# A change to a kernel

A Trainium2 kernel in raw Bass. Each change is traced through the code before it is run; then its result is given, and at the end why.

## The inputs

From the reference program:

~~~python
D_MODEL = 1024
BATCH = 1
SEQ = 256
DEPTH = 2
CTX_LEN = 256
GRID_W = 64
N_EVEN = (DEPTH + 1) // 2
N_ODD = DEPTH // 2
DEEPNORM_ALPHA = (2.0 * DEPTH) ** 0.25
DEEPNORM_BETA = (8.0 * DEPTH) ** -0.25
LN_EPS = 1e-5
RMS_EPS = 1e-6
N_MOD = 9
D_FF = 2816
MACARON_WEIGHT = 0.5
GDN_HEADS = 4
GDN_HEAD_DIM = 128
GDN_WIDTH = GDN_HEADS * GDN_HEAD_DIM
GDN_CONV = 5
GDN_CHUNK = 64
CONV_CH = D_MODEL // 2
CONV_WIDTH = 31
EVEN_SPLITS = (3 * GDN_WIDTH, 4 * GDN_WIDTH, 4 * GDN_WIDTH + 4 * GDN_HEADS)
EVEN_IN = 4 * GDN_WIDTH + 4 * GDN_HEADS + 2 * CONV_CH
EVEN_OUT = GDN_WIDTH + CONV_CH
ATT_HEADS = 8
ATT_KV_HEADS = 2
ATT_GROUP = ATT_HEADS // ATT_KV_HEADS
ATT_HEAD_DIM = 128
ATT_BLOCK = 128
ROPE_THETA = 10000.0
ODD_IN = (ATT_HEADS + 2 * ATT_KV_HEADS) * ATT_HEAD_DIM
ODD_OUT = ATT_HEADS * ATT_HEAD_DIM
HEAD_DIM = 64
A_HEADS = 8
B_HEADS = 8
M_HEADS = 4
M_HEAD_DIM = 128
BRANCH_WIDTH = 512
N_BRANCH = 3
MOBA_BLOCK = 256
MOBA_TOPK = 3
IDX_HEADS = 8
IDX_DIM = 64
def setup_inputs(seed=0):
    out = dict(first_inputs(seed))
    for name, value in second_inputs(seed + 1).items():
        if name != "x":
            out[name + "_2"] = value
    return out
def setup_inputs(seed=0):
    import zlib
    import numpy as np
    out = dict(_drawn_inputs(seed))
    spreads = {}
    factors = {'ctx': 4.92,
     'ada_b': 4.662,
     'gdn_a_log': 4.968,
     'gdn_dt_bias': 3.319,
     'gdn_out_norm': 8.0,
     'cf_dw_bias': 8.0,
     'cf_ln_g': 8.0,
     'cf_ln_b': 8.0,
     'attn_q_norm': 8.0,
     'attn_k_norm': 8.0,
     'norm_g_2': 4.277,
     'mem_norm_g_2': 8.0,
     'final_g_2': 2.722}
    for name, (base, spread) in spreads.items():
        noise = np.random.default_rng([zlib.crc32(name.encode()), seed]).standard_normal(out[name].shape)
        drawn = base * np.exp(spread * noise) if base else spread * noise
        out[name] = __import__('jax').numpy.asarray(drawn.astype(out[name].dtype))
    for name, factor in factors.items():
        out[name] = (out[name] * factor).astype(out[name].dtype)
    return out
~~~

## The kernel

This version passes the check below. Parts that the changes do not touch are left out, as marked.

~~~python
from contextlib import ExitStack
import numpy as np
import concourse.bass as bass
from concourse import mybir
F32 = mybir.dt.float32
F32R = mybir.dt.float32r
ALU = mybir.AluOpType
ACTF = mybir.ActivationFunctionType
AXX = mybir.AxisListType.X
MUL, ADD, SUB = ALU.mult, ALU.add, ALU.subtract
D, T, L = 1024, 512, 256
KD = D // 128
# ... lines 13 to 27 left out
def param_list():
# ... lines 29 to 39 left out
    for l in range(2):
# ... lines 41 to 45 left out
        add(f"mnorm2_{l}", 8, lambda a, l=l: cols(a["mem_norm_g_2"][l]))
# ... lines 47 to 102 left out
    C, S, R = np.ones((128, L)), np.zeros((128, L)), np.zeros((128, 128))
# ... lines 104 to 140 left out
    def sig(self, *key, by=None, also=None, n=1):
        name = by or SEMAPHORE.get(key[0], key[0])
        self.total[name] = self.total.get(name, 0) + n
        for k in (key, also):
            if k:
                self.at[k] = (name, self.total[name])
        return self.sems.get(name), n
    def done(self, *key):
        name, value = self.at[key] if self.sems else (None, 0)
        return self.sems.get(name), value
# ... lines 151 to 159 left out
    def wait_ge(self, sem, value):
        if sem is not None and self.seen.get(sem.name, 0) < value:
            self.seen[sem.name] = value
            self.eng.wait_ge(sem, value)
    def all(self, steps, done):
        for key in steps:
            self.wait_ge(*done(*key))
class Rot:
    def __init__(self, bufs):
        self.bufs, self.free, self.i = bufs, [[] for _ in bufs], -1
# ... lines 170 to 172 left out
        free, self.free[self.i] = self.free[self.i], None
        return self.bufs[self.i], free, self.i
    def give(self, i, *steps):
        self.free[i] = list(steps)
def halves(n):
    return [(0, 0, 256), (1, 256, 512)] if n == T else [(0, 0, n)]
def build(nc, nch, W, PRM, CST, XT, MT, OUT, stage="all"):
    ctx = ExitStack()
    with ctx:
# ... lines 182 to 185 left out
        X = sb("X", KD * T)
# ... lines 187 to 197 left out
        arow = sb("arow", 1024)
# ... lines 199 to 205 left out
        def P(name, a=0, b=None):
            t, o, w = at[name]
            return t[:, o + a:o + (w if b is None else b)]
# ... lines 209 to 221 left out
        MX = [X[:, k * T + 256:(k + 1) * T] for k in range(KD)]
        XM = [(R(k * T, T), R((KD + k) * T, T)) for k in range(KD)]
        wk = [work[:, 512 * i:512 * i + 512] for i in range(9)]
        accS, accQ, w_mean, w_rstd = wk[5:9]
# ... lines 226 to 236 left out
        R1, R2 = accS, B(20720, 512)
# ... lines 238 to 240 left out
        S = [B(18672 + d * 512, 512) for d in range(2)]
# ... lines 242 to 244 left out
        lane = [[(B(LN0 + d * 1024, 256), B(LN0 + d * 1024 + 256, 512), accQ[:, 0:256] if d else B(LN0 + 768, 256)) for d in range(2)],
                [(w_[:, 0:256], arow[:, 512 * d:512 * d + 512], w_[:, 256:512]) for d, w_ in enumerate((w_mean, w_rstd))]]
# ... lines 247 to 262 left out
        sig, done = signals.sig, signals.done
        tiles, side, ends, kinds, split_halves, split_at = [], [], set(), [], [], {}
        CUT = ("cut",)
        def order():
# ... lines 267 to 272 left out
            arows = Rot([arow[:, 0:512], arow[:, 512:1024]])
            gens, later, trickle, fillers, lower = [], [], [], [], []
            def new():
                pos["n"] += 1
                return pos["n"]
# ... lines 278 to 371 left out
            def by_token(key, name, idx, c0, w, xs, src, out, need, between=None):
# ... lines 373 to 378 left out
                for i in range(len(xs)):
                    yield "evacuate", key + (i,), out[i], both[i][0][:, 0:w], [key] + need
                    banks.give(both[i][2], ("evac",) + key + (i,))
                return [("evac",) + key + (i,) for i in range(len(xs))]
            def dual(raw, hi, lo, need, eng="pool"):
                u = new()
                yield "dual", u, raw, hi, lo, need, eng
                if eng == "pool":
                    pos["pool_before"] = ("dlo", u)
                return "dlo", u
            def spread(n, col, need):
                b, free, bi = banks.get()
                u = new()
                yield "spread", u, b, col, n, need + free
                return b, ("spread", u), bi
            def columns(n, squares):
                b, free, bi = banks.get()
                col, cfree, ci = cols_.get()
                u = new()
                yield "colsum", u, b, squares, n, free
                return u, b, bi, col, cfree, ci
            def root(n, c, scale, eps):
                u, b, bi, col, cfree, ci = c
                nb = n // 128
                yield "root", u, col[:, 0:nb], sums_in(b, nb), scale, eps, [("colsum", u)] + cfree
# ... lines 404 to 410 left out
            class Sums:
# ... lines 412 to 415 left out
                def acc(self, eng, dst, src, copy, need):
                    u = new()
# ... lines 418 to 421 left out
                def add(self, ap, need, last=False):
                    sq, free, i = sqs.get()
                    sq = sq[:, 0:self.n]
                    u = new()
# ... lines 426 to 432 left out
                    if not self.both and self.count % 2 == 0:
                        self.p = yield from self.acc("dve", accS, sq, self.count == 2, [("sq", u)] + self.p)
                        sqs.give(i, *self.p)
                        return
                    if self.both:
                        self.s = yield from self.acc(eng, accS, ap, first, need + self.s)
                    self.q = yield from self.acc(eng, accQ, sq, first, [("sq", u)] + self.q)
                    sqs.give(i, *self.q)
                def mean(self, count, eps):
                    n, nb = self.n, self.n // 128
                    bs, sfree, si = banks.get()
                    us = new()
                    yield "colsum", us, bs, [(accS, self.s)] + self.last, n, sfree
                    c = yield from columns(n, [(accQ, self.q)] + self.last_sq)
                    sqs.give(self.sq_at, ("colsum", c[0]))
                    u, b, bi, col, cfree, ci = c
                    pos["colsum"] = ("colsum", u)
# ... lines 450 to 455 left out
                def finish(self, count, eps, fills=(0, 0, 0), between=None):
                    n, nb = self.n, self.n // 128
                    if not self.both:
                        yield from fill(fills[0])
                        c = yield from columns(n, [(accQ, self.q), (accS, self.p)] + self.last_sq)
                        sqs.give(self.sq_at, ("colsum", c[0]))
                        pos["colsum"] = ("colsum", c[0])
# ... lines 463 to 480 left out
            def first_groups(ms, parts):
                G, Bc = (sm(16).rearrange("p (m s) -> p m s", s=2) for _ in range(2))
                def turn(e, row, ri):
# ... lines 484 to 486 left out
                    arows.give(ri, ("ada_t", 0, e))
# ... lines 488 to 493 left out
                def parted(k):
                    m, mi = split.pop(k)
                    t = yield from dual(m, *XM[k], [("first_mod", k)], "dve")
# ... lines 497 to 503 left out
                row, rfree, ri = arows.get()
                for e in range(2):
                    if e:
                        before, row, rfree, ri = (row, ri), *arows.get()
# ... lines 508 to 523 left out
                parts += [one_by_one(k, turn(1, row, ri) if k == 3 else ()) for k in range(2, KD)]
# ... lines 525 to 591 left out
            def norm_cols(g, b, l, i_shift, i_scale):
                G, Bc = (sm(16).rearrange("p (m s) -> p m s", s=2) for _ in range(2))
                u = new()
# ... lines 595 to 597 left out
            def gate_cols(l, i, half):
                gt = sm(16).rearrange("p (m s) -> p m s", s=2)
                u = new()
# ... lines 601 to 603 left out
            def residual(key, bank, bi, k, n, gate, sums, xneed):
                u = new()
                yield "residual", u, k, n, bank, gate[0], [key, gate[1]], xneed
                banks.give(bi, ("res_x", u))
                def squares():
                    return sums.add(Xt[k][:, 0:n], [("res_x", u)], k == KD - 1)
# ... lines 610 to 613 left out
            class Norm:
                def __init__(self, n, keep, g, b, nxt):
                    self.n, self.keep, self.g, self.b, self.nxt, self.u = n, keep, g, b, nxt, new()
# ... lines 617 to 620 left out
                def chain(self, sums):
                    self.need = sums.q
                    self.mean, self.r = yield from sums.finish(D, "eps5")
                def tile(self, k):
# ... lines 625 to 634 left out
                    t = yield from dual(m[:, 0:n], XM[k][0][:, 0:n], XM[k][1][:, 0:n], self.read[k])
# ... lines 636 to 649 left out
            def next_norm(n, keep, sums, g, b, nxt):
                norm = Norm(n, keep, g, b, nxt)
                yield from norm.chain(sums)
                return norm.xs, norm
            class Squares:
                def __init__(self, n, eps):
                    self.n, self.u = n, new()
# ... lines 657 to 661 left out
                def finish(self, count, eps, fills=(0, 0, 0), between=None):
                    c = "whole", self.b, self.bi, self.col, self.cfree, self.ci
                    pos["colsum"] = ("colsum", "whole")
# ... lines 665 to 671 left out
            def layer_norm(n, sums, g, b):
                pos["pool"] = True
                c, mean = yield from sums.mean(D, "eps5")
                u, col = c[0], c[3]
                yield "ln_sub", u, 0, n, mean[0], [mean[1]] + sums.q
# ... lines 677 to 679 left out
                for k in range(1, KD):
                    yield "ln_sub", u, k, n, mean[0], [mean[1]] + sums.q
# ... lines 682 to 699 left out
            def ffn(f, n, xs, ms, ln, nxt, early=(), late=(), free=(), parts=()):
# ... lines 701 to 720 left out
                for m in range(KF):
# ... lines 722 to 734 left out
                    h = yield from dual(t[:, 0:n], H[m][0], H[m][1], [("glu", f, m)])
# ... lines 736 to 749 left out
                sums = Sums(n, need=[pos["colsum"]] if "colsum" in pos else [])
                srcm = []
                for k in range(KD):
                    if f == 3 and k < 4:
                        yield from scaled_later(1, MN1, [("mem_v", 0)], (2 * k, 2 * k + 1), srcm)
                    b, bi = yield from linear(("down", f, k), tile_of("ffn_w_down", (l, j), 128 * k), [(H[m][0], H[m][1], [hs[m]]) for m in range(KF)], n)
                    yield from residual(("down", f, k), b, bi, k, n, gate, sums, xs[k])
                pos["auto"] = None
                yield from drain()
                if not nxt:
                    fillers.append(keys_between(1, srcm, [("attn_out", KD - 1)]))
                    return (yield from layer_norm(n, sums, *ln))
                nxt = yield from norm_cols(*nxt)
                return (yield from next_norm(n, T if f < 2 else L, sums, *ln, nxt))
# ... lines 764 to 775 left out
            def conformer_norm(freed, srcs, spread_banks):
                sums = Sums(T, need=freed + [("qe", 3, 1)])
                for m in range(4):
                    yield from sums.add(CF[m], [("conformer", 30, m)], m == 3)
                    yield CUT
                bs, sfree, si = banks.get()
                us = new()
                yield "colsum", us, bs, [(accS, sums.s)] + sums.last, T, sfree
                u, b, bi, col, cfree, ci = yield from columns(T, [(accQ, sums.q)] + sums.last_sq)
                sqs.give(sums.sq_at, ("colsum", u))
                pos["cf_sums"] = ("colsum", u)
# ... lines 787 to 796 left out
                r, rkey, ri = yield from spread(T, col[:, 8:12], [("inv", "cf")])
                cols_.give(ci, rkey)
                yield CUT
                def norm(m):
                    yield "conformer_norm", m, mean, mkey, r, rkey
                def silu(m):
                    w, free, i = tmps.get()
                    yield "conformer_silu", m, w, free
                    t = yield from dual(w, CM[m][0], CM[m][1], [("cf_silu", m), ("qe", 3, 1)])
# ... lines 806 to 814 left out
                spread_banks[:] = [mi, ri]
                yield "sqrt_table",
            def l2norm(m):
                sq, free, i = sqs.get()
                u = new()
                yield "square", u, sq, QK[m], [("qkv", m)] + free
                def stats_():
                    c = yield from columns(T, [(sq, [("sq", u)])])
                    sqs.give(i, ("colsum", c[0]))
                    yield from root(T, c, *((128.0, "eps128") if m < 4 else (1.0, "eps6")))
                    def product():
                        r, key, ri = yield from root_spread(T, c)
                        yield "qk_unit", m, r, key
                        banks.give(ri, ("qk", m))
                    later.append(product)
                later.append(stats_)
            def even_mixer(xs, ms):
                f0 = [("down", 0, KD - 1), pos["colsum"]]
                CP = Rot([two(B(26864 + i * 520, 520)) for i in range(2)])
                yield "pads", CP.bufs, f0
# ... lines 835 to 839 left out
                yield "gates_in", bab, f0
# ... lines 841 to 859 left out
                def conv_silu():
                    while silu:
                        m, ac, ai = silu.pop()
                        yield "conv_silu", m, ac, (QK + V)[m], f0
# ... lines 864 to 875 left out
                def z_of(m):
                    b, bi = yield from linear(("z", m), tile_of("even_w_in", (0,), 1536 + 128 * m), src, T)
                    yield "z_silu", m, b, f0
                    banks.give(bi, ("sz", m))
                taken = [[f0, f0], [f0, f0]]
# ... lines 881 to 947 left out
                def ending(h):
                    for d in range(2):
                        yield "scale_u", h, d
# ... lines 951 to 981 left out
                for h in range(4):
                    side = sides(h)
                    for lv in (2, 4, 8, 16, 32):
                        for d in range(2):
                            b, free, bi = banks.get()
                            yield "level_p", h, d, lv, b, free
# ... lines 988 to 990 left out
                        for d in range(2):
                            b, free, bi = banks.get()
                            yield "level_u", h, d, lv, b, free
# ... lines 994 to 1020 left out
                def head_norm(ts):
                    for t in ts:
# ... lines 1023 to 1025 left out
                        yield "head_sums", t, sq, hcol[:, 4 * t:4 * t + 4], hfree
# ... lines 1027 to 1029 left out
                    yield "head_inverse", ts, hcol[:, 4 * ts[0]:4 * ts[0] + 8]
                    for t in ts:
                        yield "head_scale", t, hcol[:, 4 * t:4 * t + 4], ts
                    yield CUT
                def own(s):
                    both = [banks.get() for _ in range(2)]
                    yield "scan_own", s, both[0][0], both[1][0], both[0][1] + both[1][1]
# ... lines 1037 to 1041 left out
                cln, early = conformer_norm(fs, srcs, spread_banks), None
                scan_banks, taken_banks = [], {}
                aside = Rot([arow[:, 0:512], arow[:, 512:1024]])
                for s in range(8):
                    bw = [banks.get() for _ in range(2)] if s else []
                    scan_banks[:] = [x[2] for x in bw]
                    for d, (bank, free, bi) in enumerate(bw):
                        yield "scan_v", s, d, bank, free
                    if s == 1:
                        yield from cstep(1, True)
                    if s < 7:
                        kt, ki = keys
                        for d in range(2):
                            b, free, bi = banks.get()
                            yield "scan_s", s, d, b, free, kt
# ... lines 1057 to 1060 left out
                    for d, (bank, free, bi) in enumerate(bw):
# ... lines 1062 to 1065 left out
                        yield "scan_out", s, d, bank, c in seen, ot if apart else None, ofree + fs if apart else [], pos["pool_before"]
# ... lines 1067 to 1087 left out
                def heads(k):
# ... lines 1089 to 1093 left out
                    if 3 <= k < 7:
# ... lines 1095 to 1097 left out
                        r, rfree, ri = tmps.get()
                        yield "head_out", h, r, b, rfree
                        banks.give(bi, ("ho", h))
                        t = yield from dual(r, HM[h][0], HM[h][1], [("ho", h)] + fm, "dve")
                        tmps.give(ri, t)
# ... lines 1103 to 1106 left out
                sums = Sums(T, need=fm + [pos["cf_sums"]])
# ... lines 1108 to 1115 left out
                for k in range(KD):
# ... lines 1117 to 1120 left out
                    yield from residual(("out", k), b, bi, k, T, gate, sums, xs[k])
                nxt = yield from norm_cols("ln_g01", "ln_b01", 0, 6, 7)
                return (yield from next_norm(T, T, sums, "ln_g01", "ln_b01", nxt))
            def attend(items, PB, PT):
                def scores(its):
                    entries, res = [], []
                    for it in its:
# ... lines 1128 to 1130 left out
                        u = new()
                        entries.append((u, it, b, free, p, pfree, st, sfree))
                        res.append((it, (u, p, pi), bi, si))
                    yield "scores", entries
# ... lines 1135 to 1138 left out
                    def exponents():
                        yield "softmax", entries
# ... lines 1141 to 1161 left out
                def values_two(first, second):
                    pair = [(it, u, pt) for it, (u, pt, _) in (first, second)]
                    b, free, bi = banks.get()
                    u = new()
# ... lines 1166 to 1175 left out
                while a or c or n < len(slots):
# ... lines 1177 to 1185 left out
                    if n < len(slots) and slots[n]:
                        exponents = yield from scores(slots[n])
                    n += 1
                    yield CUT
            def rope(raw, need, names, out, ofree, release, u=None):
                u = u or new()
                def now():
                    b, free, bi = banks.get()
                    t, tfree, ti = tmps.get()
                    yield "rope", u, b, free, raw, need, names, t, tfree, out, ofree
                    banks.give(bi, ("rope_s", u))
                    tmps.give(ti, ("rope", u))
                    release(("rope", u))
                later.append(now)
                return "rope", u
            def tiles_at(a, n=4, w=256):
# ... lines 1202 to 1223 stand in the diff
                banks.give(bi, ("evac", "km", l, m))
            def keys_between(l, srcm, need):
                for m in range(4):
                    bank, free, bi = banks.get()
                    for k, (hi, lo, xneed) in enumerate(srcm):
                        tile = yield from take(tile_of("w_mem_kv_2", (l,), 128 * m)(k))
                        yield "linear", ("mem_k", l, m), bank, free, k, KD, tile, (hi, lo), xneed, L
                        if k % 2 and k < KD - 1:
                            yield CUT
                    yield "evacuate", ("km", l, m), KM[l][m], bank[:, 0:L], [("mem_k", l, m)] + need
                    banks.give(bi, ("evac", "km", l, m))
                    yield CUT
            def memory_values(l, srcm, need, between=None):
                return (yield from by_token(("mem_v", l), "w_mem_kv_2", (l,), 512, 512, [(0, 128), (128, 256)], srcm, VM, need, between))
            def odd_mixer(xs, ms):
                first, first_q, second = yield from side_by_side(
                    [("attn_in", m) for m in (8, 0, 9)], [tile_of("attn_w_in", (0,), 128 * m) for m in (8, 0, 9)], [(*XM[k], ms.m[k]) for k in range(KD)], (T, L, T), ms.between)
                yield from run_later()
                f0 = [("down", 2, KD - 1), pos["colsum"]]
                Q = [B(8192 + h * 256, 256) for h in range(8)]
                K = [B(10240 + h * 512, 512) for h in range(2)]
                VK = [B(11264 + k * 256, 256) for k in range(4)]
                QS, root_of = [sm(2) for _ in range(8)], {}
                O = [(R(12288 + h * 256, 256), R(14336 + h * 256, 256)) for h in range(8)]
                PB = Rot([B(16384 + i * 512, 512) for i in range(3)])
# ... lines 1249 to 1255 stand in the diff
                                                    [(XM[k][0][:, 0:n], XM[k][1][:, 0:n], ms.m[k]) for k in range(KD)], n))
                    sq, free, i = sqs.get()
                    u = new()
                    yield "square", u, sq[:, 0:n], b[:, 0:n], [("attn_in", m)] + free
                    u2 = f"head{m}"
                    if m < 8:
                        raw, wfree, wi_ = raws.get()
                        yield "head_gain", u2, raw[:, 0:n], b[:, 0:n], g, [("attn_in", m)] + wfree + f0
                        if bi is not None:
                            banks.give(bi, ("sq", u), ("hu", u2))
                        later.append(lambda: query_roots(m, n, sq, i, u))
                        rope(raw, [("hu", u2)], ("rotT", "ropeC", "ropeS"), dst, f0, lambda t: raws.give(wi_, t), u2)
                        return
                    def stats_():
                        c = yield from columns(n, [(sq, [("sq", u)])])
                        sqs.give(i, ("colsum", c[0]))
                        yield from root(n, c, 1.0 / 128, "eps6")
                        later.append(lambda: product(c))
                    def product(c):
                        b2, key, i2 = yield from root_spread(n, c)
                        r, rfree, ri = tmps.get()
                        raw, wfree, wi_ = raws.get()
                        yield "head_unit", u2, n, r[:, 0:n], b2[:, 0:n], [key] + rfree, raw[:, 0:n], b[:, 0:n], g, wfree + f0
# ... lines 1279 to 1281 left out
                        tmps.give(ri, ("hu", u2))
                        rest = []
                        if n > L:
                            yield "head_rest", u2, dst[:, L:n], raw[:, L:n], f0
                            rest = [("hrest", u2)]
                        rope(raw, [("hu", u2)], ("rotT", "ropeC", "ropeS"), dst, f0, lambda t: raws.give(wi_, t, *rest), u2)
                    later.append(stats_)
                def query_roots(m, n, sq, i, u):
                    c, b, bi, col, cfree, ci = yield from columns(n, [(sq, [("sq", u)])])
                    sqs.give(i, ("colsum", c))
                    yield "root", c, col[:, 0:2], sums_in(b, 2), 1.0, "eps128", [("colsum", c)] + cfree
# ... lines 1293 to 1297 left out
                sums = Sums(L, both=False, need=f0)
                xs4 = [(i * 128, i * 128 + 128) for i in range(4)]
                srcv = [(*XM[k], ms.m[k]) for k in range(KD)]
                yield from headnorm(9, T, "kn", K[1], second)
                def between(k):
                    if k in (1, 3, 5):
                        yield from run_later()
                    if k == 1:
                        yield from headnorm(0, 256, "qn", Q[0], first_q)
                    if k >= 2:
                        for i in ((0, 1, 2), (3, 4), (5, 6), (7,), (), ())[k - 2]:
# ... lines 1309 to 1317 stand in the diff
                            def sink(o, t, h=h, i=i):
                                hi, lo = (x[:, i * 128:(i + 1) * 128] for x in O[h])
                                tO[h, i] = yield from dual(o, hi, lo, [t], "dve")
                                return tO[h, i]
                            g = h // 4
                            yield {"spans": [(0, 512)], "q": [Q[h][:, i * 128:(i + 1) * 128]], "k": K[g], "need": [("rope", f"head{h}"), ("rope", f"head{8 + g}"), ("hrest", f"head{8 + g}")],
                                   "scale": (QS[h][:, i:i + 1], lambda h=h: root_of[h]), "mask": None, "v": [VK[k][:, g * 128:(g + 1) * 128] for k in range(4)],
                                   "vneed": tV, "rows": slice(0, 128), "sink": sink}
                tO = {}
                gens.append(attend(zip(items()), PB, PT))
# ... lines 1328 to 1335 stand in the diff
                    if h < 8:
                        yield from headnorm(h, 256, "qn", Q[h])
                        yield from pump()
                yield from flush()
# ... lines 1340 to 1346 stand in the diff
                    b, bi = yield from linear(("attn_out", k), tile_of("attn_w_out", (0,), 128 * k), srcs, L)
                    yield from residual(("attn_out", k), b, bi, k, L, gate, sums, xs[k])
                nxt = yield from norm_cols("ln_g11", "ln_b11", 1, 6, 7)
                return (yield from next_norm(L, L, sums, "ln_g11", "ln_b11", nxt))
            def odd_values(xs4, src, VK, need, between):
                both = [banks.get() for _ in range(4)]
                for k in range(KD):
                    yield from between(k)
                    tile = yield from take([("attn_w_in", (0,), 128 * k, 128, 1280, 256, 0)], 256)
                    yield "by_token", ("attn_v",), [b[0][:, 0:256] for b in both], sum((b[1] for b in both), []), k, tile, xs4, src[k]
                yield from flush()
                for i in range(4):
                    yield "evacuate", ("attn_v", i), VK[i], both[i][0][:, 0:256], [("attn_v",)] + need
                    banks.give(both[i][2], ("evac", "attn_v", i))
                return [("evac", "attn_v", i) for i in range(4)]
            def second_block(xs, tsum):
# ... lines 1363 to 1375 left out
                for l in range(2):
                    fl = [("w_out", 0, KD - 1)] if l else [("down", 3, KD - 1), pos["colsum"]]
                    f_mn = [("mem_v", 1)] if l else [("mem_k", 1, 3)]
                    if l:
                        fillers.append(memory_values(l, srcm, fl, lambda: iter((CUT,))))
# ... lines 1381 to 1386 left out
                    def rms_tile(k):
                        r, key, ri = r_of
                        if k < KD:
                            t_, free, i = tmps.get()
                            yield "rms_scale", l, k, t_[:, 0:L], r[:, 0:L], [key] + free
                            t = yield from dual(t_[:, 0:L], *HH[k], [("rms", l, k)] + fl)
                            tmps.give(i, t)
                            src[k][2].append(t)
                            if k == KD - 1:
                                banks.give(ri, ("rms", l, KD - 1))
# ... lines 1397 to 1404 left out
                    tKM = [("evac", "km", l, m) for m in range(4)]
                    tVM = [("evac", "mem_v", l, i) for i in range(2)]
                    def proj(piece, m):
                        return linear(("proj", l, piece, m), tile_of("w_in_2", (l,), OFF2[piece] + 128 * m), src, L)
                    def roped(key, b, bi, dst, need):
                        raw, free, i = sqs.get()
                        yield "evacuate", key, raw[:, 0:L], b[:, 0:L], [key] + free
                        banks.give(bi, ("evac",) + key)
                        return rope(raw, [("evac",) + key], ("prT", "prC", "prS"), dst, need, lambda t: sqs.give(i, t))
# ... lines 1414 to 1441 left out
                    yield "evacuate", ("index_weights", l), wt[0:8, 0:L], b[0:8, 0:L], [("wi_mm", l)] + wfree
                    banks.give(bi, ("evac", "index_weights", l))
# ... lines 1444 to 1451 left out
                    def index():
                        yield "index_start", l, IDX, fl
                        for m in range(4):
# ... lines 1455 to 1459 left out
                            for h, q, k, (b, free, bi), (rl, rfree, ri) in heads:
                                banks.give(bi, ("relu", l, h))
                                tmps.give(ri, ("idx", l, h))
# ... lines 1463 to 1469 left out
                    def branch_heads(Q, tQ, K, tK, V, tV, G, tG, Y, tY, mask, mneed):
                        for h in range(8):
                            rows_ = slice(64 * (h % 2), 64 * (h % 2) + 64)
                            m = h // 2
                            def sink(o, t, m=m):
                                w, free, i = tmps.get()
                                u = new()
                                yield "gate_out", u, w[:, 0:L], o, G[m], [t, tG[m]] + free
                                def parts():
                                    x = yield from dual(w[:, 0:L], *Y[m], [("gate_out", u)] + fl + f_mn, "dve")
# ... lines 1480 to 1511 left out
                    def memory_heads():
                        for h in range(4):
                            def sink(o, t, h=h):
                                w, free, i = tmps.get()
                                u = new()
                                yield "gate_out", u, w[:, 0:L], o, GM[h], [t, tGM[h]] + free
                                x = yield from dual(w[:, 0:L], *YM[h], [("gate_out", u)] + fl + f_mn)
# ... lines 1519 to 1540 left out
                    t_mg, srcm = [], []
                    fmg = [tY[0][-1], tY[1][-1], tY[2][-1]]
                    for m in range(KD):
# ... lines 1544 to 1551 left out
                        def parts(m=m, acc=acc, ai=ai):
                            x = yield from dual(acc, *MG[m], [("merge", l, m, 2)] + fmg)
# ... lines 1554 to 1557 left out
                    tsum = Sums(L, both=False, need=[pos["colsum"]])
                    yield "sqrt_table",
                    for k in range(KD):
                        if l == 0 and k < 4:
                            yield from scaled_later(1, MN1, [("branch", 0, KD - 1, 2)], (2 * k, 2 * k + 1), srcm)
# ... lines 1563 to 1571 left out
                r, key, ri = yield from tsum.finish(D, "eps6")
# ... lines 1573 to 1592 left out
        for _ in order():
# ... lines 1594 to 1654 left out
        def tensor_program(pe, w):
# ... lines 1656 to 1726 left out
            def colsum(u, b, squares, n, free):
# ... lines 1728 to 1733 left out
                ins.then_inc(*sig("colsum", u))
# ... lines 1735 to 1740 left out
            def square_sum(u, k, b, sq, n, need, free):
# ... lines 1742 to 1746 left out
                ins.then_inc(*sig("square_sum", u, k, also=("colsum", "whole") if k == KD - 1 else None))
# ... lines 1748 to 1822 left out
            def level_p(h, d, lv, b, free):
# ... lines 1824 to 1832 left out
            def level_u(h, d, lv, b, free):
# ... lines 1834 to 1863 left out
            def scan_v(s, d, bank, free):
# ... lines 1865 to 1873 left out
            def scan_s(s, d, b, free, kt):
# ... lines 1875 to 1882 left out
            def scan_own(s, b0, b1, free):
# ... lines 1884 to 1902 left out
            def scores(entries):
# ... lines 1904 to 1907 left out
                for i, (s0, s1) in enumerate(spans):
                    for u, it, b, *_ in entries:
                        ins = pe.matmul(b[:, s0:s1], it["q"][i], it["k"][:, 0:s1 - s0], start=True, stop=True)
                        if i == len(spans) - 1:
                            ins.then_inc(*sig("scores", u))
# ... lines 1913 to 1954 left out
            def index_turn(l, wt, b, free, fl):
                w.wait_ge(*done("evac", "index_weights", l))
# ... lines 1957 to 1969 left out
            run({f.__name__: f for f in (
                tables, linear, linear_hi, linear_lo, by_token, ada, ada_raw, ada_turn, colsum, square_sum, warm, spread, gate_columns, tail_columns, turn_kv,
                gram, gate_rows, unit_turn, decays, level_p, level_u, u_values, w_keys, scan_v, scan_s, scan_own, head_turn,
                scores, probs_turn, values, values_two, rope, index_weights, index_turn, index_heads)})
        def scalar_program(act, w):
# ... lines 1975 to 1996 left out
            def dual(u, raw, hi, lo, need, eng):
                w.all(need, done)
                act.activation(hi, raw, ACTF.Copy).then_inc(*sig("dhi", u))
            def evacuate(key, out, b, need):
                w.all(need, done)
                act.activation(out, b, ACTF.Copy).then_inc(*sig("evac", *key))
# ... lines 2003 to 2046 left out
            def gates_in(bab, f0):
                w.wait_ge(*done("ab"))
                w.all(f0, done)
# ... lines 2050 to 2060 left out
            def conv_silu(m, ac, dst, f0):
                w.wait_ge(*done("conv", m))
                w.all(f0, done)
# ... lines 2064 to 2068 left out
            def z_silu(m, b, f0):
                w.wait_ge(*done("z", m))
                w.all(f0, done)
# ... lines 2072 to 2118 left out
            def scan_out(s, d, bank, again, apart, free, before):
# ... lines 2120 to 2150 left out
            def head_unit(u, n, r, b2, need, raw, b, g, wfree):
                w.all(need, done)
                act.activation(r, b2, ACTF.Copy).then_inc(*sig("hu_r", u))
            def softmax(entries):
# ... lines 2155 to 2171 left out
            def index_heads(l, heads, need, IDX):
                for h, q, k, (b, free, bi), (rl, rfree, ri) in heads:
# ... lines 2174 to 2176 left out
            run({f.__name__: f for f in (
                tables, start, ada_load, cond_load, cond_silu, split_hi, dual, evacuate, ada_row, square, root, deviation, sqrt_table, first_scale, glu, ln_mod, ln_shift, ln_update,
                gates_in, gates_exp, gates_ratio, short_conv, conv_silu, conv_glu, z_silu, tail_columns, turn_kv, decay, unit_turn, decays, q_copy,
                u_values, w_keys, tail_keys, scan_out, head_squares, conformer_silu, head_root, head_gain, head_unit, softmax, probs_turn, gated, index_heads)})
        def vector_program(dve, w):
# ... lines 2182 to 2190 left out
            def start():
# ... lines 2192 to 2195 left out
                dve.memset(arow[:, :], 0.0).then_inc(*sig("arow_0"))
# ... lines 2197 to 2209 left out
            def dual(u, raw, hi, lo, need, eng):
                if eng == "dve":
                    w.wait_ge(*done("dhi", u))
                    dve.tensor_tensor(lo, raw, hi, SUB).then_inc(*sig("dlo", u, by="dlo_dve"))
# ... lines 2214 to 2240 left out
            def moments(u, us, bs, b, col, nb, count, cfree):
                m, v = col[:, 0:nb], col[:, 4:4 + nb]
                w.wait_ge(*done("colsum", us))
# ... lines 2244 to 2248 left out
                w.wait_ge(*done("colsum", u))
# ... lines 2250 to 2313 left out
            def gates_in(bab, f0):
                w.wait_ge(*done("ab"))
                w.all(f0, done)
# ... lines 2317 to 2421 left out
            def level_p(h, d, lv, b, free):
# ... lines 2423 to 2427 left out
            def level_u(h, d, lv, b, free):
# ... lines 2429 to 2432 left out
            def scale_u(h, d):
# ... lines 2434 to 2439 left out
            def scan_v(s, d, bank, free):
# ... lines 2441 to 2444 left out
            def scan_s(s, d, b, free, kt):
# ... lines 2446 to 2456 left out
            def scan_out(s, d, bank, again, apart, free, before):
# ... lines 2458 to 2466 left out
            def scan_own(s, b0, b1, free):
# ... lines 2468 to 2474 left out
            def conformer_norm(m, mean, mkey, r, rkey):
# ... lines 2476 to 2480 left out
            def head_sums(t, sq, col, need):
# ... lines 2482 to 2484 left out
            def head_inverse(ts, col):
                w.wait_ge(*done("hsd", ts[0]))
                dve.reciprocal(col, col).then_inc(*sig("hinv", ts[0]))
            def head_scale(t, col, ts):
                w.wait_ge(*done("hinv", ts[0]))
                o4 = o_tok[t].rearrange("p (h n) -> p h n", h=4)
                dve.tensor_tensor(o4, o4, col.unsqueeze(2).broadcast_to([128, 4, 128]), MUL).then_inc(*sig("hscale", t))
            def head_out(h, r, b, need):
                w.wait_ge(*done("hturn", h))
                w.all(need, done)
                w.wait_ge(*done("sz", h))
                r4, b4, z4 = (x.rearrange("p (t q i) -> p t q i", q=2, i=64) for x in (r, b, SZ[h]))
# ... lines 2497 to 2509 stand in the diff
                dve.scalar_tensor_tensor(raw, b, P(g), r, MUL, MUL).then_inc(*sig("hu", u))
            def scores(entries):
                for u, it, b, free, p, pfree, st, sfree in entries:
                    src, n, spans = b, len(it["q"]), it["spans"]
                    w.wait_ge(*done("scores", u))
                    w.all(sfree, done)
                    if it["mask"]:
                        mask, need = it["mask"]
                        w.all(pfree, done)
                        w.all(need, done)
                        dve.tensor_tensor(p[:, 0:384], b[:, 0:384], mask, ADD).then_inc(*sig("masked", u))
# ... lines 2521 to 2533 left out
            def softmax(entries):
# ... lines 2535 to 2556 left out
            def index_heads(l, heads, need, IDX):
                w.wait_ge(*done("wi", l))
                for h, q, k, (b, free, bi), (rl, rfree, ri) in heads:
# ... lines 2560 to 2595 left out
                w.wait_ge(*done("merge", l, m, n - 1))
                dve.tensor_tensor(acc, acc, t, ADD).then_inc(*sig("merge", l, m, n))
            def add_x(l, k, b):
                x = Xt[k][:, 0:L]
                w.wait_ge(*done("w_out", l, k))
                dve.tensor_tensor(x, x, b, ADD).then_inc(*sig("x2", l, k))
            def final(k, r, key):
                x = Xt[k][:, 0:L]
                w.wait_ge(*done(*key))
                dve.scalar_tensor_tensor(x, x, P("fin_g", k, k + 1), r, MUL, MUL).then_inc(*sig("final", k))
            run({f.__name__: f for f in (
# ... lines 2607 to 2613 stand in the diff
                w.wait_ge(*done("prm"))
                w.wait_ge(*done("cst"))
            def split_lo(h, use):
                if use and split_at[h] % 2:
                    w.wait_ge(*done("hi", h))
                    pool.tensor_tensor(lo_half(h), raw_half(h), hi_half(h), SUB).then_inc(*sig("lo", h, by="lo_pool"))
            def dual(u, raw, hi, lo, need, eng):
                if eng == "pool":
                    w.wait_ge(*done("dhi", u))
                    pool.tensor_tensor(lo, raw, hi, SUB).then_inc(*sig("dlo", u, by="dlo_pool"))
            def acc_pool(u, dst, src, copy, need):
# ... lines 2625 to 2627 left out
            def pads(cps, f0):
                w.all(f0, done)
# ... lines 2630 to 2658 left out
            def scan_out(s, d, bank, again, apart, free, before):
# ... lines 2660 to 2680 left out
            run({f.__name__: f for f in (tables, split_lo, dual, acc_pool, pads, decay, decayed, unit, tail_keys, scan_out,
# ... lines 2682 to 2738 left out
~~~

## The check

Each version is built for the chip and then run in the instruction-level simulator with its race detector on. The run must end, and the outputs must be finite and agree with the reference within bounds. A version can fail by a data race, a semaphore race, a deadlock, NaN or inf, wrong values, a read of memory that it has not written, or a refusal by the build. The simulator fills memory that was never written with NaN and refuses most reads of bytes that still belong to an earlier tile.

## Change 1, to the kernel above

~~~diff
--- before.py
+++ after.py
@@ -1202,22 +1202,16 @@
                 return [B(a + i * w, w) for i in range(n)]
             KM, VM = [tiles_at(21760), [arow[:, i * 256:(i + 1) * 256] for i in range(4)]], tiles_at(22784, 2, 512)
             MN1 = [(R(23808 + i * 256, 256), R(25856 + i * 256, 256)) for i in range(KD)]
-            mem_ready = [("mem_unit", k) for k in range(KD)]
             def scaled_later(l, MN, need, ks, srcm):
                 for k in ks:
                     t_, free, i = tmps.get()
                     u = new()
-                    yield "mem_scale", u, l, k, t_[:, 0:L], free
+                    yield "mem_scale", u, l, k, t_[:, 0:L], w_mean[:, 0:L], free + [("evac", "mem_r")]
                     def parts(k=k, t_=t_, i=i, u=u):
                         t = yield from dual(t_[:, 0:L], *MN[k], [("mem_scale", u)] + need)
                         tmps.give(i, t)
                         srcm.append((*MN[k], [t]))
                     later.append(parts)
-            def scaled_memory(l, MN, raw, need, k):
-                u = new()
-                yield "mem_scale", u, l, k, raw[k], need
-                t = yield from dual(raw[k], *MN[k], [("mem_scale", u)] + need)
-                return (*MN[k], [t])
             def memory_keys(l, m, srcm, need):
                 b, bi = yield from linear(("mem_k", l, m), tile_of("w_mem_kv_2", (l,), 128 * m), srcm, L)
                 yield "evacuate", ("km", l, m), KM[l][m], b[:, 0:L], [("mem_k", l, m)] + need
@@ -1249,7 +1243,7 @@
                 PT = Rot([B(17920 + i * 512, 512) for i in range(3)])
                 raws = Rot([B(19456 + i * 512, 512) for i in range(3)])
                 MN = [(R(23808 + i * 256, 256), R(25856 + i * 256, 256)) for i in range(8)]
-                MR = [w_[:, i * 256:(i + 1) * 256] for w_, n in ((arow, 4), (w_mean, 2), (w_rstd, 2)) for i in range(n)]
+                MR = [w_[:, i * 256:(i + 1) * 256] for w_, n in ((arow, 4), (w_rstd, 2), (accS, 2)) for i in range(n)]
                 yield "load_memory", sum(ms.read, [])
                 def headnorm(m, n, g, dst, r=None):
                     b, bi = r or (yield from linear(("attn_in", m), tile_of("attn_w_in", (0,), 128 * m),
@@ -1309,9 +1303,9 @@
                             yield from sums.add(MX[i], [("m",)], i == KD - 1)
                 tV = yield from odd_values(xs4, srcv, VK, f0, between)
                 r, key, ri = yield from sums.finish(D, "eps6")
+                scaled = [new() for _ in range(KD)]
                 for k in range(KD):
-                    yield "mem_unit", k, r[:, 0:L], key
-                banks.give(ri, ("mem_unit", KD - 1))
+                    yield "mem_scale", scaled[k], 0, k, MR[k], r[:, 0:L], [key] + f0
                 def items():
                     for h in range(8):
                         for i in range(2):
@@ -1328,8 +1322,12 @@
                 srcm = []
                 for h in range(1, 5):
                     yield from headnorm(h, 256, "qn", Q[h])
-                    for k in (2 * h - 2, 2 * h - 1):
-                        srcm.append((yield from scaled_memory(0, MN, MR, f0, k)))
+                    for k in ((0, 1, 2), (3, 4, 5), (6, 7), ())[h - 1]:
+                        t = yield from dual(MR[k], *MN[k], [("mem_scale", scaled[k])] + f0)
+                        srcm.append((*MN[k], [t]))
+                    if h == 1:
+                        yield "evacuate", ("mem_r",), w_mean[:, 0:L], r[:, 0:L], [("mem_scale", scaled[KD - 1])]
+                        banks.give(ri, ("evac", "mem_r"))
                 for h in range(5, 9):
                     yield from memory_keys(0, h - 5, srcm, f0)
                     yield from pump()
@@ -1340,7 +1338,7 @@
                 yield from memory_values(0, srcm, f0, pump)
                 yield from drain()
                 gate = yield from gate_cols(1, 5, 1.0)
-                sums = Sums(L, need=[pos["colsum"]])
+                sums = Sums(L, need=[pos["colsum"]] + srcm[6][2] + srcm[7][2])
                 yield "sqrt_table",
                 srcs = [(*O[h], [tO[h, 0], tO[h, 1]]) for h in range(8)]
                 for k in range(KD):
@@ -2497,13 +2495,9 @@
                 for q in range(2):
                     ins = dve.scalar_tensor_tensor(r4[:, :, q], b4[:, :, 1 - q], P("onorm"), z4[:, :, q], MUL, MUL)
                 ins.then_inc(*sig("ho", h))
-            def mem_unit(k, r, key):
-                w.wait_ge(*done(*key))
-                dve.tensor_tensor(MX[k], MX[k], r, MUL).then_inc(*sig("mem_unit", k))
-            def mem_scale(u, l, k, t, free):
-                w.wait_ge(*done("mem_unit", k))
-                w.all(free, done)
-                dve.tensor_scalar(t, MX[k], P(f"mnorm2_{l}", k, k + 1), None, MUL).then_inc(*sig("mem_scale", u))
+            def mem_scale(u, l, k, t, r, need):
+                w.all(need, done)
+                dve.scalar_tensor_tensor(t, MX[k], P(f"mnorm2_{l}", k, k + 1), r, MUL, MUL).then_inc(*sig("mem_scale", u))
             def head_unit(u, n, r, b2, need, raw, b, g, wfree):
                 w.wait_ge(*done("hu_r", u))
                 w.all(wfree, done)
@@ -2607,7 +2601,7 @@
                 tables, start, split_lo, dual, ada_turn, ada_vec, ada_mod, acc_dve, moments, inverse, norm_cols, gate_cols, residual, glu, first_mod, ln_sub, ln_mul,
                 ln_mod, alpha_cols, ln_gain, gates_in, gates_exp, gates_ratio, gates_series0, gates_series1, gates_series2, gates_scan, gates_back,
                 gates_rest, short_conv, qk_unit, conv_glu, conformer, gate_columns, tail_columns, decay, decayed, unit,
-                level_p, level_u, scale_u, scan_v, scan_s, scan_out, scan_own, conformer_norm, head_sums, head_inverse, head_scale, head_out, mem_unit, mem_scale, head_unit, scores, softmax,
+                level_p, level_u, scale_u, scan_v, scan_s, scan_out, scan_own, conformer_norm, head_sums, head_inverse, head_scale, head_out, mem_scale, head_unit, scores, softmax,
                 rope, rms_scale, index_turn, index_heads, top8, select, gate_out, merge, add_x, final)})
         def gpsimd_program(pool, w):
             def tables():
~~~

### Trace

1. Hunks in order.
 - `mem_ready` and `scaled_memory` go. `scaled_later` passes `w_mean[:, 0:L]` and adds `("evac", "mem_r")` to the needs.
 - `MR` goes from arow(4), w_mean(2), w_rstd(2) to arow(4), w_rstd(2), accS(2).
 - The eight `mem_unit` steps become eight `mem_scale` steps reading the PSUM tile `r`. The bank's `give` moves away.
 - In the loop over h = 1..4, `dual` splits `MR[k]` in groups of 3, 3, 2, 0. After h = 1, `r` is copied to `w_mean` under key `("mem_r",)` and the bank is given back.
 - The attention-output `Sums` waits also for `srcm[6][2] + srcm[7][2]`.
 - On the vector queue `mem_unit` goes, and `mem_scale` becomes one `scalar_tensor_tensor`. The handler list loses `mem_unit`.

2. Arithmetic. Before, MX became MX·r in place, then t = MX·g. Now t = (MX·g)·r, with MX left raw. For layer 0, r is the bank. For layer 1, r is the copy in `w_mean`. Does anything still expect MX normalised? The printed readers are `sums.add(MX[i], [("m",)], ...)`, before r exists, and `mem_scale`. Both calls in `scaled_later`, from `ffn` with f == 3 and from `second_block`, now pass `w_mean`. The product is equal up to fp32 rounding.

3. Operand legality. `scalar_tensor_tensor(t, MX[k], P(...), r, MUL, MUL)` has in0 in SBUF, a [128, 1] pointer scalar, and in1 in PSUM for layer 0. The Trainium skill's PSUM page allows VectorE at most one tensor input from PSUM, so this holds. In layer 1 both tensors are in SBUF on all 128 partitions, so they start in the same quadrant. Widths: MX[k] 256, r 256, MR[k] 256, t_ 256.

4. MR slots: k = 0..3 in arow[0:1024], k = 4, 5 in w_rstd[0:512], k = 6, 7 in accS[0:256] and accS[256:512]. Eight entries for KD = 8. accS, accQ, w_mean and w_rstd are wk[5..8], 512 columns each and disjoint.

5. Does `mem_scale` k = 6 overwrite accS while the memory sums still need it? Those sums are `Sums(L, both=False, need=f0)`, with accS[:, 0:256] filled by `acc("dve", accS, ...)` and read by `columns(n, [(accQ, self.q), (accS, self.p)] + self.last_sq)`. The step waits on `key`, the spread of the root. `root` needs `("colsum", u)`, so the PE read of accS has completed. For accS[256:512] the last user is the preceding norm's T-wide sum, whose colsum is ahead of `pos["colsum"]` in f0. That overlap closes with `[key] + f0`.

6. When does accS get written next? `sums = Sums(L, need=[pos["colsum"]] + srcm[6][2] + srcm[7][2])`. Each `srcm[k][2]` is `[t]` with t = `("dlo", u)`. The gpsimd subtraction waits on `("dhi", u)`, so it stands for both readers of MR[6] and MR[7]. At this line srcm has 3 + 3 + 2 = 8 entries, so indices 6 and 7 exist. The constructor body is left out; its `need` is what `acc` consumes through `need + self.s`. Headnorms in between use `sqs` and `raws`, not accS.

7. arow and w_rstd. `mem_scale` now writes them before headnorm 1 instead of interleaved, still after f0. Could an earlier tenant be live? Before, MR[0] was written under the same f0 with no further wait, and f0 contains `("down", 2, KD-1)`, after every printed row user (`first_groups`, `aside`, the lanes). KM[1], also in arow, is evacuated with need `("attn_out", KD - 1)`, and attn_out follows the memory keys made from all eight duals. Both ends are ordered.

8. First trips of the loop. h = 1: headnorm, then duals of k = 0, 1, 2, each waiting `("mem_scale", scaled[k])`, issued before. Then evacuate `("mem_r",)` with need `scaled[7]`. h = 2: k = 3, 4, 5. h = 3: k = 6, 7. h = 4: none. `memory_keys` starts at h = 5 with srcm complete and in order k = 0..7, matching the weight rows.

9. The copy. The handler signals `sig("evac", *key)`, so the key is `("evac", "mem_r")`, exactly what `scaled_later` and `banks.give` name. It runs on ScalarE only and reads r after VectorE's last read of it, since `scaled[7]` is the last of eight on one queue. That also separates ACT and DVE in the bank. The next owner of the bank waits for the copy through the give.

10. Is the bank held too long? It used to be returned after the eight unit steps; now `headnorm(1)` runs while it is out. That call takes one bank in `linear`, and deferred steps such as `query_roots` and `rope` take one each. `Rot.get` is left out and so is the number of banks, so an exhausted rotation cannot be shown. Few banks are asked for inside the span, and the give comes in issue order before the next headnorm.

11. Deadlock. Every new wait names a step yielded earlier: key and f0 before `mem_scale`, `scaled[k]` before dual, `scaled[7]` before the copy, the copy before layer 1's scaling and before the bank's next owner, the duals of k = 6 and 7 before the attention-output `Sums`. No cycle appears among them.

12. Removed waits. `mem_unit` waited on `key`; the new `mem_scale` waits on `[key] + f0`. The DMA of MX is ordered through square on `("m",)`, colsum, root, spread. Layer 1 waited on `mem_unit`; now it waits on the copy, which itself follows layer 0's scaling.

13. Does anything overwrite w_mean[0:256] between the copy and the last layer-1 scaling in `second_block` at l = 0? Printed users are `lane[1]`, belonging to the even mixer, which has ended, and the old MR, now moved off it. In between run the norm of ln_g11, `ffn` 3, `layer_norm` and the first branch layer. The printed norm path keeps the mean through colsum, `moments` on `col` and `spread` to a PSUM bank, as `conformer_norm` shows. Lines 463 to 480 and most of 1363 to 1451 are left out, so the tail of `finish` and the index buffers cannot be checked. No printed line writes w_mean there.

14. MX itself must stay raw through the same span. `residual` and `add_x` touch only columns 0:L of Xt, while MX is columns 256:512. It survives.

15. Weighing. accS reuse, bank release, key names and loop indices all close on printed lines. The riskiest new access is the long-lived copy in `w_mean`, ordered by `free + [("evac", "mem_r")]`, with a remaining doubt in unseen writers; second is the bank held across headnorm 1. No failure follows from the printed code, so the forecast is that the version passes.

Verdict before the run: it passes the check (chance of passing: 77 in 100).

### Result

The version passed the check. It also gave the right result on a Trainium2 chip.

## Why change 1 passed

A near version failed with a data race:

~~~text
PsumBankConflict: PSUM bank conflict (core 0): Activation READ(ps5) and the earlier DVE READ(ps5) both use PSUM bank 5, partitions 0-31, and nothing orders them: the earlier instruction is DVE instruction #2167 and engine Activation is only synchronized with DVE instructions through #2159.
[cut]
~~~

From that version to this one:

~~~diff
--- before.py
+++ after.py
@@ -1307,6 +1307,4 @@
                 for k in range(KD):
                     yield "mem_scale", scaled[k], 0, k, MR[k], r[:, 0:L], [key] + f0
-                yield "evacuate", ("mem_r",), w_mean[:, 0:L], r[:, 0:L], [key]
-                banks.give(ri, ("mem_scale", scaled[KD - 1]), ("evac", "mem_r"))
                 def items():
                     for h in range(8):
@@ -1328,4 +1326,7 @@
                         t = yield from dual(MR[k], *MN[k], [("mem_scale", scaled[k])] + f0)
                         srcm.append((*MN[k], [t]))
+                    if h == 1:
+                        yield "evacuate", ("mem_r",), w_mean[:, 0:L], r[:, 0:L], [("mem_scale", scaled[KD - 1])]
+                        banks.give(ri, ("evac", "mem_r"))
                 for h in range(5, 9):
                     yield from memory_keys(0, h - 5, srcm, f0)
~~~

The new version leaves the eight `mem_scale` steps on the vector queue reading the PSUM bank `r`, and has ScalarE copy that same bank into `w_mean`. That sharing is the easiest place to break.

The near version yielded the copy straight after the loop with need `[key]`. That key only says the bank was filled; it orders nothing against the VectorE reads. The message reports it: an Activation READ of ps5 and an earlier DVE READ of ps5, with Activation synchronized only through DVE #2159 while the earlier read is #2167. The gap of eight equals the eight `mem_scale` steps, so #2167 is likely the last of them; the message does not name it.

The passing version gives the copy the need `[("mem_scale", scaled[KD - 1])]`. Waiting on the eighth covers all eight, because VectorE is strict FIFO, as the Trainium skill's PSUM page says. `banks.give(ri, ("evac", "mem_r"))` then holds the next owner behind the copy, hence behind all eight reads.

The rule is in the message and on that same page: two engines in one bank and quadrant must be ordered, ScalarE-read with VectorE-read included, and on trn2 such a pair, with the two streams overlapping, raised `PSUM_COLLISION` on 20 of 20 executes. The near version on a chip: not run. Moving the copy after the first headnorm is not what removes the race; the need is.

The trace in hindsight. One clause is false: step 7 says that MR[0] was written before under f0 "with no further wait", but the old `mem_scale` also waited on `("mem_unit", k)`, which itself waited on `key`. The step's conclusion stands, because the new `mem_scale` waits on `[key] + f0`.

Step 9 decided it: it quotes the copy's wait on `scaled[7]`, the last of eight on one queue, and says this separates ACT and DVE in the bank, the very pair the near version's message reports. Step 15 ranked the long life of `w_mean` and the held bank higher and did not list that pair.

Left-out lines carried parts of steps 6 (the `Sums` constructor), 10 (`Rot.get` and the number of banks) and 13 (the tail of `finish`, the index buffers). The result settles 10 and 13 for this version: it built and ended, and the outputs agreed, so the bank was not exhausted and the `w_mean` copy was good when layer 1 read it.

To carry over. When a change leaves several VectorE reads on a PSUM bank and adds a ScalarE read in the same bank and quadrant, check that the ScalarE step is ordered after the last VectorE read and not only after the key that filled the bank; two reads collide too.
